# A change to a kernel

A Trainium2 kernel in Tile. Each change is traced through the code before it is run; then its result is given, and at the end why.

## The inputs

From the reference program:

~~~python
D_MODEL = 1024
BATCH = 1
SEQ = 256
DEPTH = 1
N_MIXERS = 2
D_FF = 4 * D_MODEL
EPS = 1e-6
GLA_HEADS = 4
GLA_DK = D_MODEL // 2
GLA_DV = D_MODEL
GLA_HEAD_K = GLA_DK // GLA_HEADS
GLA_HEAD_V = GLA_DV // GLA_HEADS
GLA_GATE_RANK = 16
GLA_GATE_NORM = 16.0
GLA_CHUNK = 64
GLA_IN = 2 * GLA_DK + 2 * GLA_DV + GLA_GATE_RANK
FOX_HEADS = 16
FOX_HEAD_DIM = D_MODEL // FOX_HEADS
FOX_BLOCK = 128
FOX_IN = 3 * D_MODEL + FOX_HEADS + D_MODEL
DEPTH_2 = 2
GRID_W = 64
CTX_LEN = 256
N_MIXERS_2 = 4
HEAD_DIM = 64
ROPE_THETA = 10000.0
NA_HEADS = 16
NA_WIN_H = 8
NA_WIN_W = 16
GQA_HEADS = 16
GQA_KV_HEADS = 4
SWA_HEADS = 16
SWA_KV_HEADS = 2
SWA_WINDOW = 128
Q_BLOCK = 128
LRU_WIDTH = D_MODEL
LRU_BLOCKS = 16
LRU_BLOCK_DIM = LRU_WIDTH // LRU_BLOCKS
CONV_WIDTH = 4
LRU_C = 8.0
FFN_HIDDEN = ((8 * D_MODEL + 2) // 3 + 255) // 256 * 256
N_MOD = 6
MASK_VALUE = -1e30
N_NA_LAYERS = (DEPTH_2 + 3) // N_MIXERS_2
N_GQA_LAYERS = (DEPTH_2 + 2) // N_MIXERS_2
def setup_inputs(seed=0):
    out = dict(first_inputs(seed))
    for name, value in second_inputs(seed + 1).items():
        if name != "x":
            out[name + "_2"] = value
    return out
def setup_inputs(seed=0):
    import zlib
    import numpy as np
    out = dict(_drawn_inputs(seed))
    spreads = {}
    factors = {'norm_mix_2': 8.0,
     'norm_ffn_2': 6.633,
     'norm_final_2': 2.713,
     'na_rpb_2': 8.0,
     'gqa_q_gain_2': 8.0,
     'gqa_k_gain_2': 8.0}
    for name, (base, spread) in spreads.items():
        noise = np.random.default_rng([zlib.crc32(name.encode()), seed]).standard_normal(out[name].shape)
        drawn = base * np.exp(spread * noise) if base else spread * noise
        out[name] = __import__('jax').numpy.asarray(drawn.astype(out[name].dtype))
    for name, factor in factors.items():
        out[name] = (out[name] * factor).astype(out[name].dtype)
    return out
~~~

## The kernel

This version passes the check below. Parts that the changes do not touch are left out, as marked.

~~~python
from contextlib import ExitStack
import numpy as np
import concourse.bass as bass
import concourse.tile as tile
from concourse import mybir
from concourse._compat import with_exitstack
F32 = mybir.dt.float32
F32R = mybir.dt.float32r
BF16 = mybir.dt.bfloat16
U8 = mybir.dt.uint8
AF = mybir.ActivationFunctionType
ALU = mybir.AluOpType
AX = mybir.AxisListType
P = 128
D = 1024
KD = D // P
S = 256
N2 = 2 * S
NT = S // P
EPS = 1e-6
NEG = -3.0e38
NF = 4096 // P
FH = 2816
NFT = FH // P
HALF = NFT // 2
LEVELS = (1, 2, 4, 8, 16, 32, 64)
C_IDENT, C_TRI, C_COS, C_SIN, C_END = 0, 128, 256, 384, 512
# ... lines 28 to 61 left out
UNITS = _units()
SLOT = {s: i for i, s in enumerate(dict.fromkeys(UNITS))}
@with_exitstack
def net(ctx, tc, x, xt, vecs, gk_w, gk_up, gk_b, g_onorm, wst, final_norm, ctx_in, ctx_t, ada, ada_b, cvec,
        norm_final, rpb, q_gain, k_gain, cmat, cmask, out):
    nc = tc.nc
    V, A, G, T = nc.vector, nc.scalar, nc.gpsimd, nc.tensor
    sb = ctx.enter_context(tc.tile_pool(name="sb", bufs=1))
    ps = ctx.enter_context(tc.tile_pool(name="ps", bufs=1, space=bass.MemoryType.PSUM))
    dr = ctx.enter_context(tc.tile_pool(name="dr", bufs=1, space=bass.MemoryType.DRAM))
    ctr = [0]
    def nm(s):
        ctr[0] += 1
        return f"{s}_{ctr[0]}"
    NT2 = 58
    NW = 12
    def t2(shape, dt=F32):
        return sb.tile([P] + shape, dt, tag="t", bufs=NT2, name=nm("t"))
    def p4(shape, dt=F32):
        return sb.tile([P] + shape, dt, tag="w", bufs=NW, name=nm("p"))
    def col(n=8):
        return sb.tile([P, n], F32, tag="c", bufs=40, name=nm("c"))
    def bank(dt=F32):
        return ps.tile([P, 512], dt, tag="bank", bufs=8, name=nm("b"))
    def const(shape, name, dt=F32):
        return sb.tile(shape, dt, name=name)
# ... lines 88 to 99 left out
    def bcast_row(dst, src, lo, n):
        nc.sync.dma_start(out=dst, in_=bass.AP(tensor=src.tensor, offset=src.offset + lo, ap=[[0, P], [1, n]]))
    raws, convs = {}, {}
    wpos = [0, 0, 0]
    cap = [3]
    def w_load(upto):
        while wpos[0] < min(upto, len(UNITS)):
            raw = sb.tile([P, 1024], F32, tag="raw", bufs=5, name=nm("raw"))
            nc.sync.dma_start(out=raw, in_=wst[SLOT[UNITS[wpos[0]]]])
            raws[wpos[0]] = raw
            wpos[0] += 1
    def w_split(upto):
        while wpos[1] < min(upto, len(UNITS)):
            i = wpos[1]
            raw = raws.pop(i)
            n = 512 if UNITS[i][0] == "h" and UNITS[i][1] == "ffn_out0" and (UNITS[i][2] % HALF) == HALF - 1 else 1024
            h = sb.tile([P, 1024], F32R, tag="w", bufs=NW, name=nm("wh"))
            l = sb.tile([P, 1024], F32R, tag="w", bufs=NW, name=nm("wl"))
            A.copy(out=h[:, :n], in_=raw[:, :n])
            V.tensor_tensor(out=l[:, :n], in0=raw[:, :n], in1=h[:, :n], op=ALU.subtract)
            convs[i] = (h, l)
            wpos[1] += 1
    def wnext(kind):
        i = wpos[2]
        assert UNITS[i][:len(kind)] == kind, (UNITS[i], kind)
        wpos[2] += 1
        w_load(max(i + 1, wpos[1]) + 4)
        w_split(i + 1)
        while wpos[1] < len(UNITS) and wpos[1] - wpos[2] + 1 < cap[0]:
            w_load(wpos[1] + 4)
            w_split(wpos[1] + 1)
        return convs.pop(i)
    def mm3(o, lh, ll, rh, rl, first, last):
        T.matmul(o, lhsT=lh, rhs=rh, start=first, stop=False)
        T.matmul(o, lhsT=ll, rhs=rh, start=False, stop=False)
        T.matmul(o, lhsT=lh, rhs=rl, start=False, stop=last)
    def inv_root(o, ms, n, eps=EPS):
        G.tensor_scalar(out=ms, in0=ms, scalar1=eps, scalar2=None, op0=ALU.add)
        G.tensor_tensor(out=o, in0=ms, in1=mhalf[:, 0:n], op=ALU.pow)
    def root_of(ms):
        V.scalar_tensor_tensor(out=ms[:, 2:3], in0=ms[:, 0:1], scalar=EPS, in1=ms[:, 1:2], op0=ALU.add, op1=ALU.add)
        G.tensor_tensor(out=ms[:, 3:4], in0=ms[:, 2:3], in1=mhalf[:, 0:1], op=ALU.pow)
        return ms[:, 3:4]
    def rstd_of(halves):
        junk = [t2([512]), t2([512])]
        ms = col()
        for hf in range(2):
            A.activation(out=junk[hf], in_=halves[hf], func=AF.Square, scale=1.0 / 32.0,
                         accum_out=ms[:, hf:hf + 1])
        return root_of(ms), junk
    def normed(halves):
        r, xn = rstd_of(halves)
        for hf in range(2):
            V.tensor_scalar(out=xn[hf], in0=halves[hf], scalar1=r, scalar2=None, op0=ALU.mult)
        return xn
    def to_T(*args):
        for _ in to_T_steps(*args):
            pass
    def to_T_steps(xns, dst, t0, scale=None, bias=None):
        n = P * len(xns)
        for k in range(KD):
            pt = bank()
            for i, xn in enumerate(xns):
                T.transpose(out=pt[:, i * P:(i + 1) * P], in_=xn[k // 4][:, (k % 4) * P:(k % 4 + 1) * P],
                            identity=ident)
            h, l = dst[k][0][:, t0:t0 + n], dst[k][1][:, t0:t0 + n]
            if scale is None:
                A.copy(out=h, in_=pt[:, :n])
                V.tensor_tensor(out=l, in0=pt[:, :n], in1=h, op=ALU.subtract)
            elif bias is None:
                A.activation(out=h, in_=pt[:, :n], func=AF.Copy, scale=scale[:, k:k + 1])
                V.scalar_tensor_tensor(out=l, in0=pt[:, :n], scalar=scale[:, k:k + 1], in1=h,
                                       op0=ALU.mult, op1=ALU.subtract)
            else:
                r = t2([n])
                if k % 2:
                    A.activation(out=r, in_=pt[:, :n], func=AF.Identity, scale=scale[:, k:k + 1],
                                 bias=bias[:, k:k + 1])
                else:
                    V.tensor_scalar(out=r, in0=pt[:, :n], scalar1=scale[:, k:k + 1], scalar2=bias[:, k:k + 1],
                                    op0=ALU.mult, op1=ALU.add)
                A.copy(out=h, in_=r)
                V.tensor_tensor(out=l, in0=r, in1=h, op=ALU.subtract)
            yield
    def new_T(n=KD):
        ts_ = [t2([2, S], F32R) for _ in range(n)]
        return [(z[:, 0, :], z[:, 1, :]) for z in ts_]
    def new_T2():
        return [(t2([N2], F32R), t2([N2], F32R)) for _ in range(KD)]
    def xs(X, k, t0, n):
        return X[k][0][:, t0:t0 + n], X[k][1][:, t0:t0 + n]
    def mm_f(o, u, X, k, t0, n, first, last):
        h, l = u
        mm3(o, h[:, k * P:(k + 1) * P], l[:, k * P:(k + 1) * P], *xs(X, k, t0, n), first, last)
    def mm_r(acs, u, xp, t, first, last):
        h, l = u
        for hf in range(2):
            c = slice(hf * 512, (hf + 1) * 512)
            mm3(acs[hf], xp[0][:, t * P:(t + 1) * P], xp[1][:, t * P:(t + 1) * P], h[:, c], l[:, c], first, last)
    def mm_h(o, u, j, xp, t, first, last):
        h, l = u
        c = slice(j * 512, (j + 1) * 512)
        mm3(o, xp[0][:, t * P:(t + 1) * P], xp[1][:, t * P:(t + 1) * P], h[:, c], l[:, c], first, last)
# ... lines 203 to 205 left out
    def mod(L, ci, v):
        assert (L, v) in ready
        return modc[(L, ci, v)]
    site = [0]
    def ada_jobs(jobs):
        steps = [(L, v, both, k) for L, v, both in jobs for k in range(KD)]
        loaded = {}
        def load(n):
            if n < len(steps):
                L, v, _, k = steps[n]
                loaded[n] = sb.tile([P, D], F32, tag="ada", bufs=2, name=nm("a"))
                nc.sync.dma_start(out=loaded[n], in_=ada[(L * 6 + v) * KD + k])
        later = []
        def advance():
            for z in list(later):
                if z[0] < site[0]:
                    z[0] = site[0]
                    if next(z[1], "end") == "end":
                        later.remove(z)
# ... lines 225 to 243 left out
    def ada_finish(L, v, n_c):
# ... lines 245 to 251 left out
        if v in (2, 5):
            yield
            for ci in range(n_c):
                grows[(L, ci, v)] = dr.tile([D], F32, name=nm("row"))
# ... lines 256 to 260 left out
    def load_gates(L, v):
        for ci in range(2):
            for half in range(2):
                if (L, ci, v) in grows:
                    gates[(L, ci, v, half)] = t2([512])
                    bcast_row(gates[(L, ci, v, half)], grows[(L, ci, v)], 512 * half, 512)
    def run(gen, n=1):
        for _ in range(n):
            next(gen, None)
    def ada_run(gen, n=1):
        site[0] += 1
        for _ in range(n):
            f = next(gen, None)
        if f is not None:
            f()
# ... lines 276 to 278 left out
    gkT, gkup, gkbias = t2([S]), t2([512]), t2([512])
    in_order = tc.manual_schedule(engines={mybir.EngineType.SP, mybir.EngineType.Activation, mybir.EngineType.DVE})
    in_order.__enter__()
    for n in range(KD // 2):
        nc.sync.dma_start(out=xraw[n], in_=xt[:, 2 * n:2 * n + 2, :])
# ... lines 284 to 287 left out
        for hf in range(2):
# ... lines 289 to 310 left out
    def later_operands():
        for n in range(2):
            mf = t2([4, P])
            m = min(4, len(LEVELS) - 4 * n)
            nc.sync.dma_start(out=mf[:, 0:m, :], in_=cmask[:, 4 * n:4 * n + m, :])
            G.tensor_copy(out=masks[:, 4 * n:4 * n + m, :], in_=mf[:, 0:m, :])
        bcast_row(gon, g_onorm, 0, 256)
    def conditioning():
        nc.sync.dma_start(out=bcol, in_=ada_b)
        for ci in range(2):
            bcast_row(crow[ci], cvec, ci * D, D)
    rx = [col() for _ in range(NT)]
    def norm_factors():
        for t in range(NT):
            r, _ = rstd_of(xin[t])
            G.tensor_copy(out=rx[t][:, 0:1], in_=r)
            G.tensor_tensor(out=rx[t][:, 1:2], in0=r, in1=r, op=ALU.mult)
            G.tensor_scalar(out=rx[t][:, 2:3], in0=r, scalar1=1.0 / 16.0, scalar2=None, op0=ALU.mult)
    qT, kT, bT = [[t2([2, S]) for _ in range(2)] for _ in range(3)]
    las, zs, es = [], [t2([512]) for _ in range(NT)], [t2([512]) for _ in range(NT)]
    def decay_sums(t):
        pb = bank()
        for h in range(4):
            T.matmul(pb[:, h * P:(h + 1) * P], lhsT=las[t][:, h * P:(h + 1) * P], rhs=tri, start=True, stop=True)
        for h in range(2):
            A.copy(out=bT[h][:, :, t * P:(t + 1) * P],
                   in_=pb[:, h * S:(h + 1) * S].rearrange("p (h t) -> p h t", h=2))
    for f in range(8):
# ... lines 339 to 370 left out
        if f == 5:
            later_operands()
            cap[0] = 5
        if f == 7:
            decay_sums(0)
    in_order.__exit__(None, None, None)
    in_order = tc.manual_schedule(engines={mybir.EngineType.Activation})
    in_order.__enter__()
    AT = [t2([4, P]) for _ in range(NT)]
    ATc = t2([4, P])
    ident4 = ident.rearrange("p (o t) -> p o t", o=1).to_broadcast([P, 4, P])
    def level_diag():
        yield
        for t in range(NT):
            pd = bank()
            sl = slice(t * P, (t + 1) * P)
            for h in range(4):
                T.matmul(pd[:, h * P:(h + 1) * P], lhsT=kT[h // 2][:, h % 2, sl], rhs=qT[h // 2][:, h % 2, sl],
                         start=True, stop=True)
            V.tensor_tensor(out=AT[t], in0=pd.rearrange("p (h t) -> p h t", h=4), in1=ident4, op=ALU.mult)
    def level(li):
# ... lines 392 to 408 left out
        for t in range(NT):
            pl = bank()
            for h in range(4):
                o = (h % 2) * S + t * P
                X = xf[h // 2][1][:, o:o + P]
# ... lines 414 to 435 left out
    def core_step():
        if open_:
            run(open_.pop(0))
        if core:
            open_.append(core.pop(0))
            run(open_[-1])
    vtok = []
    ac = [[bank() for _ in range(2)] for _ in range(NT)]
    for k in range(KD):
        u = wnext(("r", "w_in", k))
        for t in range(NT):
            mm_r(ac[t], u, xT[k], t, k == 0, k == KD - 1)
        if k == 0:
            decay_sums(1)
        if k == 2:
            conditioning()
        if k == 5:
            cap[0] = 3
        core_step()
    for t in range(NT):
        d = [t2([512]) for _ in range(2)]
        for hf in range(2):
# ... lines 458 to 463 left out
    def gate_half(hf, between):
        ac = [bank() for _ in range(NT)]
        for kp in range(4):
            u = wnext(("h", "w_in", 2 * kp, 2048 + 512 * hf))
            for j in range(2):
                k = 2 * kp + j
                for t in range(NT):
                    mm_h(ac[t], u, j, xT[k], t, k == 0, k == KD - 1)
            between(kp)
        for t in range(NT):
# ... lines 474 to 481 left out
        for hf in range(2):
# ... lines 483 to 494 left out
    def gated_heads(t, hf):
        for h in (2 * hf, 2 * hf + 1):
            vs = slice((h % 2) * 256, (h % 2 + 1) * 256)
            V.scalar_tensor_tensor(out=ys[t][hf][:, vs], in0=ost[t][hf][:, vs], scalar=sums[t][1][:, h:h + 1],
                                   in1=sg[t][hf][:, vs], op0=ALU.mult, op1=ALU.mult)
    yT = new_T()
    def heads_T(ks):
        for k in ks:
            pt = bank()
            for t in range(NT):
                T.transpose(out=pt[:, t * P:(t + 1) * P], in_=ys[t][k // 4][:, (k % 4) * P:(k % 4 + 1) * P],
                            identity=ident)
            h, l = yT[k]
            A.copy(out=h, in_=pt[:, :S])
            V.tensor_tensor(out=l, in0=pt[:, :S], in1=h, op=ALU.subtract)
# ... lines 510 to 514 left out
    def second(kp):
        if kp == 0:
            for t in range(NT):
                heads_out(t)
            for t in range(NT):
                gated_heads(t, 0)
        if kp == 2:
            heads_T(range(4))
        if kp in (1, 3):
            ada_run(adaA)
    gate_half(1, second)
    in_order.__exit__(None, None, None)
    def residual(res, ac):
        for hf in range(2):
            V.tensor_tensor(out=res[hf], in0=ac[hf], in1=res[hf], op=ALU.add)
    ac = [[bank() for _ in range(2)] for _ in range(NT)]
    late = []
    for k in range(KD):
# ... lines 533 to 536 left out
        if k < KD - 5:
            for t in range(NT):
                mm_r(ac[t], u, yT[k], t, k == 0, False)
        else:
            late.append((k, u))
    heads_T(range(4, KD))
    hT = new_T()
    for t in range(NT):
        for k, u in late:
            if (t, k) == (1, KD - 1):
                to_T([xin[0]], hT, 0, vc[:, V_FFN0, :])
            mm_r(ac[t], u, yT[k], t, False, k == KD - 1)
        residual(xin[t], ac[t])
    late.clear()
    def tok_up(src, us, finish):
        for t in range(NT):
            o = bank()
            for kp in range(4):
                if t == 0:
                    if kp == 3:
                        to_T([xn[1]], src, P, *finish[1:])
                    us.append(wnext(finish[0]))
                for j in range(2):
                    mm_h(o, us[kp], j, src[2 * kp + j], t, kp + j == 0, kp + j == 4)
            yield t, o
    def tok_T(r, t, zs):
        pt = bank()
        for i in range(len(zs)):
            T.transpose(out=pt[:, i * P:(i + 1) * P], in_=r[:, i * P:(i + 1) * P], identity=ident)
        for i, z in enumerate(zs):
            h, l = [y[:, t * P:(t + 1) * P] for y in z]
            A.copy(out=h, in_=pt[:, i * P:(i + 1) * P])
            V.tensor_tensor(out=l, in0=pt[:, i * P:(i + 1) * P], in1=h, op=ALU.subtract)
# ... lines 570 to 572 left out
    for t, o in tok_up(hT, us, (("h", "ff1"), vc[:, V_FFN0, :])):
# ... lines 574 to 576 left out
        toks.append(r)
    us.clear()
    ac = [[bank() for _ in range(2)] for _ in range(NT)]
    for t in range(NT):
        r, _ = rstd_of(xin[t])
        rr.append(col())
        G.tensor_tensor(out=rr[t][:, 0:1], in0=r, in1=r, op=ALU.mult)
    def ctx_tiles():
        ts_ = []
        for t in range(NT):
            c = [t2([512]) for _ in range(2)]
            for hf in range(2):
                nc.sync.dma_start(out=c[hf], in_=ctx_in[t * P:(t + 1) * P, hf * 512:(hf + 1) * 512])
            ts_.append(c)
        return ts_
# ... lines 592 to 614 left out
    def up1():
        u = wnext(("f", "ff1"))
        pu = bank()
        for k in range(KD):
            mm_f(pu[:, :S], u, hT, k, 0, S, k == 0, k == KD - 1)
        r = t2([S])
        A.activation(out=r, in_=pu[:, :S], func=AF.Relu)
        A.activation(out=r, in_=r, func=AF.Square)
        z = t2([2, S], F32R)
        A.copy(out=z[:, 0, :], in_=r)
        V.tensor_tensor(out=z[:, 1, :], in0=r, in1=z[:, 0, :], op=ALU.subtract)
        return z[:, 0, :], z[:, 1, :]
# ... lines 627 to 631 left out
    def na_bias(head):
        if head < 16:
            biases[head] = t2([NT, S])
            nc.sync.dma_start(out=biases[head], in_=rpb[head])
    for f in range(NF):
# ... lines 637 to 640 left out
        for t in range(NT):
            mm_r(ac[t], u, cur, t, f == 0, f == NF - 1)
        if f < 20:
            ada_run(adaA) if f % 4 != 3 else None
        elif f < 28:
            run(adaA, 8)
            ada_run(adaB) if f % 4 != 3 else None
        if f == 16:
# ... lines 649 to 651 left out
        elif f == 20:
            aT = new_T2()
            ctx_T = ctx_parts(rc, mod(0, 1, 1), mod(0, 1, 0))
            run(ctx_T)
        elif f > 20:
            run(ctx_T)
    na_bias(0)
    na_bias(1)
# ... lines 660 to 662 left out
    for hf in range(2):
        bcast_row(fnb[hf], final_norm, 512 * hf, 512)
    for t in range(NT):
        for hf in range(2):
            V.scalar_tensor_tensor(out=lat[t][hf], in0=ac[t][hf], scalar=rr[t][:, 0:1], in1=lat[t][hf],
                                   op0=ALU.mult, op1=ALU.add)
        r, _ = rstd_of(lat[t])
        for hf in range(2):
# ... lines 671 to 674 left out
    def v_half(hf, tiles, units=None, between=None):
        ac = {t: bank() for t in tiles}
        for kp in range(4):
# ... lines 678 to 682 left out
            for j in range(2):
                k = 2 * kp + j
                for t in tiles:
                    mm_h(ac[t], u, j, aT[k], t, k == 0, k == KD - 1)
            if tiles[0] == 0 or hf == 0 and kp < 3:
                ada_run(adaB)
# ... lines 689 to 807 left out
    def staged(units, fill, done):
        live, after = [], []
        for n in range(len(units) + 8):
            if after and next(after[0], "end") == "end":
                after.pop(0)
                if after:
                    next(after[0], None)
            if n < len(units):
                g = units[n]()
                next(g, None)
                live.append((n, g))
            fill(n)
            keep = []
            for m, g in sorted(live, key=lambda z: -z[0]):
                if m == n or next(g, "end") != "end":
                    keep.append((m, g))
                else:
                    after += done(m)
            live = keep
        assert not live
        for g in after:
            run(g, 9)
    for _ in na_proj(0):
        pass
    order = [(pr, e, kind) for pr in range(KD) for e in range(2) for kind in (2, 0, 1)]
    oc_acc = {}
    def oproj_ctx():
        ac = [bank() for _ in range(2)]
        oc_acc[0] = ac
        for kp in range(4):
            u = wnext(("h", "na_o", 2 * kp, 0))
            for j in range(2):
                k = 2 * kp + j
                while oT[k] is None:
                    yield
                for t in range(2):
                    mm_h(ac[t], u, j, oT[k], 2 + t, k == 0, k == KD - 1)
                    yield
    def chain():
        for pr in range(1, KD):
            yield from na_proj(pr)
        yield from oproj_ctx()
    steps = chain()
    run(steps, 5)
    def fill(n):
        if n < len(order):
            run(steps, (n + 1) * 16 // 6 - n * 16 // 6 if n < 40 else 2)
        if n % 6 == 0:
            ada_run(adaB, 100 if n == 36 else 1)
        if n == 42:
            load_gates(0, 2)
    def done(m):
        pr, r = divmod(m, 6)
        return [na_pv(pr)] if r == 5 else []
    staged([lambda z=z: na_unit(*z) for z in order], fill, done)
    def gated(res, acs, L, ci, v, hf):
        tmp = t2([512])
        V.tensor_tensor(out=tmp, in0=acs, in1=gates[(L, ci, v, hf)], op=ALU.mult)
        V.tensor_tensor(out=res[hf], in0=tmp, in1=res[hf], op=ALU.add)
    hc = ctx_tiles()
    run(steps, 100)
    for t in range(2):
        gated(hc[t], oc_acc[0][t], 0, 1, 2, 0)
    def o_half(hf, t0, res, ci, between=None):
        ac = [bank() for _ in range(2)]
        for kp in range(4):
            if kp == 2 and between is not None:
                between()
            u = wnext(("h", "na_o", 2 * kp, 512 * hf))
            for j in range(2):
                k = 2 * kp + j
                for t in range(2):
                    mm_h(ac[t], u, j, oT[k], t0 + t, k == 0, k == KD - 1)
        for t in range(2):
            gated(res[t], ac[t], 0, ci, 2, hf)
# ... lines 883 to 888 left out
    def ffn_act(pa, pg_, n):
        a = t2([n])
        A.activation(out=a, in_=pa[:, :n], func=AF.Silu)
        V.tensor_tensor(out=a, in0=pg_[:, :n], in1=a, op=ALU.mult)
        if n > S:
            h, l = t2([n], F32R), t2([n], F32R)
        else:
            z = t2([2, n], F32R)
            h, l = z[:, 0, :], z[:, 1, :]
        A.copy(out=h, in_=a)
        V.tensor_tensor(out=l, in0=a, in1=h, op=ALU.subtract)
        return h, l
    def ffn_up(L, src, n):
        ps_ = []
        for _ in range(2):
            u = wnext(("f", f"ffn_in{L}"))
            o = bank()
            for k in range(KD):
                mm_f(o[:, :n], u, src, k, 0, n, k == 0, k == KD - 1)
            ps_.append(o)
        return ffn_act(*ps_, n)
    def ffn_up_first(src):
        us, os_ = [], []
        for _ in range(4):
            us.append(wnext(("f", "ffn_in0")))
            os_.append(bank())
            for k in range(KD):
                mm_f(os_[-1][:, S:N2], us[-1], src, k, S, S, k == 0, k == KD - 1)
        to_T(xn, src, 0, mod(0, 0, 4), mod(0, 0, 3))
        z = []
        for n in range(4):
            for k in range(KD):
                mm_f(os_[n][:, 0:S], us[n], src, k, 0, S, k == 0, k == KD - 1)
            if n % 2:
                z.append(ffn_act(*os_[n - 1:n + 1], N2))
        return z
    def ffn_down0(hf, uu, tiles, between=None):
        ac = {t: bank() for t in tiles}
        for f2 in range(0, HALF, 2):
            u = wnext(("h", "ffn_out0"))
            for j in range(min(2, HALF - f2)):
                f = f2 + j
                for t in tiles:
                    mm_h(ac[t], u, j, uu[f], t, f == 0, f == HALF - 1)
            ada_run(adaC)
            if f2 == 4 and between is not None:
                between()
        for t in tiles:
            gated((lat + hc)[t], ac[t], 0, t // 2, 5, hf)
    gq, gkk = const([P, 64], "gq"), const([P, 64], "gkk")
    bcast_row(gq, q_gain, 0, 64)
    bcast_row(gkk, k_gain, 0, 64)
    cs = t2([2 * P])
    nc.sync.dma_start(out=cs, in_=cmat[:, C_COS:])
    tabs = {}
    for name, g in (("q", gq), ("k", gkk)):
        for t in range(NT):
            cg, sg_ = const([P, 64], f"cg{name}{t}"), const([P, 64], f"sg{name}{t}")
            cos = cs[:, 64 * t:64 * t + 64]
            sin = cs[:, P + 64 * t:P + 64 * t + 64]
            G.tensor_tensor(out=cg, in0=cos, in1=g, op=ALU.mult)
            sv, gv, dv = [z.rearrange("p (a b c) -> p a b c", a=2, b=2) for z in (sin, g, sg_)]
            for b in range(2):
                G.tensor_tensor(out=dv[:, :, b, :], in0=sv[:, :, b, :], in1=gv[:, :, 1 - b, :], op=ALU.mult)
            tabs[(name, t)] = (cg, sg_)
    for part in range(2):
        uu = []
        for f in range(HALF):
            if part == 0 and f < 2:
                uu += ffn_up_first(fT) if f == 0 else []
            else:
                uu.append(ffn_up(0, fT, N2))
            ada_run(adaC, 2)
        if part == 0:
            load_gates(0, 5)
            for hf in range(2):
                ffn_down0(hf, uu, (2, 3, 0, 1))
        else:
            for hf in range(2):
                ffn_down0(hf, uu, (2, 3))
            xn = [normed(t) for t in hc]
            ffn_down0(0, uu, (0, 1))
            bT2 = new_T2()
            ada_run(adaC, 100)
            cap[0] = 7
            ffn_down0(1, uu, (0, 1), lambda: to_T(xn, bT2, S, mod(1, 1, 1), mod(1, 1, 0)))
            xn = [normed(t) for t in lat]
    def bc_h(tab, nh):
        return tab.rearrange("p (o d) -> p o d", o=1).to_broadcast([P, nh, 64])
    def roped(y, nh, tab):
        cg, sg_ = tab
        a, b = t2([nh, 64]), t2([nh, 64])
        V.tensor_tensor(out=a, in0=y, in1=bc_h(cg, nh), op=ALU.mult)
        yield
        yv, bv = [z.rearrange("p h (a b c) -> p h a b c", a=2, b=2) for z in (y, b)]
        sv = sg_.rearrange("p (o a b c) -> p o a b c", o=1, a=2, b=2)
        for bb in range(2):
            V.tensor_tensor(out=bv[:, :, :, bb, :], in0=yv[:, :, :, 1 - bb, :],
                            in1=sv[:, :, :, bb, :].to_broadcast([P, nh, 2, 16]), op=ALU.mult)
        yield
        V.tensor_tensor(out=a, in0=a, in1=b, op=ALU.add)
        return a
    kHs = [t2([N2], F32R) for _ in range(4)]
    kLs = [t2([N2], F32R) for _ in range(4)]
    vg = [None] * 4
    kv_units = []
    def kv_steps(ac):
        for kp in range(4):
            if 2 in ac:
                kv_units.append(wnext(("h", "gqa_qkv", 2 * kp, D)))
                u = kv_units[-1]
            else:
                u = kv_units.pop(0)
            for j in range(2):
                k = 2 * kp + j
                for t in ac:
                    mm_h(ac[t], u, j, bT2[k], t, k == 0, k == KD - 1)
                    yield
    def kv_pass(tiles):
        ac = {t: bank() for t in tiles}
        for _ in kv_steps(ac):
            pass
        return ac
    def heads(src, n):
        return src[:, 0:64 * n].rearrange("p (h d) -> p h d", d=64)
    def kv_finish(ac, t):
        sq = t2([4, 64])
        ms, rs = col(), col()
        A.activation(out=sq, in_=heads(ac[t], 4), func=AF.Square, scale=0.125)
        vg[t] = t2([256])
        A.copy(out=vg[t], in_=ac[t][:, 256:512])
        yield
        V.tensor_reduce(out=ms[:, :4], in_=sq, axis=AX.X, op=ALU.add)
        inv_root(rs[:, :4], ms[:, :4], 4)
        if t >= 2:
            y = t2([4, 64])
            V.tensor_tensor(out=y, in0=heads(ac[t], 4), in1=bc_h(gkk, 4), op=ALU.mult)
        else:
            y = yield from roped(heads(ac[t], 4), 4, tabs[("k", t)])
        yield
        V.tensor_tensor(out=y, in0=y, in1=rs[:, :4].rearrange("p (h o) -> p h o", o=1).to_broadcast([P, 4, 64]),
                        op=ALU.mult)
        kd, ke = t2([4, 2, 64], F32R), t2([4, 2, 64], F32R)
        for u in range(2):
            A.copy(out=kd[:, :, u, :], in_=y)
        yield
        V.tensor_tensor(out=ke[:, :, 0, :], in0=y, in1=kd[:, :, 0, :], op=ALU.subtract)
        A.copy(out=ke[:, :, 1, :], in_=ke[:, :, 0, :])
        yield
        yield
        kv_T(t, (kd, ke))
    def kv_T(t, kde):
        pos = ((t + 2) % 4) * P
        for src, dst in zip(kde, (kHs, kLs)):
            pt = bank(F32R)
            for h in range(4):
                T.transpose(out=pt[:, h * P:(h + 1) * P], in_=src[:, h, :, :].rearrange("p u d -> p (u d)"),
                            identity=identr)
            for h in range(4):
                if dst is kHs:
                    A.copy(out=dst[h][:, pos:pos + P], in_=pt[:, h * P:(h + 1) * P])
                else:
                    V.tensor_copy(out=dst[h][:, pos:pos + P], in_=pt[:, h * P:(h + 1) * P])
    def q_proj(hf, ac):
        for kp in range(4):
            u = wnext(("h", "gqa_qkv", 2 * kp, 512 * hf))
            for j in range(2):
                k = 2 * kp + j
                for t in range(2):
                    mm_h(ac[t], u, j, bT2[k], t, k == 0, k == KD - 1)
                    yield
    q1_units = []
    def q_proj1(ac, t):
        for kp in range(4):
            if t == 0:
                q1_units.append(wnext(("h", "gqa_qkv", 2 * kp, 512)))
            for j in range(2):
                k = 2 * kp + j
                mm_h(ac[t], q1_units[kp], j, bT2[k], t, k == 0, k == KD - 1)
                yield
    qst, qf = {}, {}
    def q_finish(hf, ac, t):
        sq = t2([8, 64])
        ms, rs = col(), col()
        qf[(hf, t)] = rs
        A.activation(out=sq, in_=heads(ac[t], 8), func=AF.Square)
        yield
        V.tensor_reduce(out=ms, in_=sq, axis=AX.X, op=ALU.add)
        inv_root(rs, ms, 8, 64 * EPS)
        yield
        y = yield from roped(heads(ac[t], 8), 8, tabs[("q", t)])
        yield
        qds = []
        for j in range(2):
            qd = t2([4, 2, 64], F32R)
            A.copy(out=qd[:, :, 0, :], in_=y[:, 4 * j:4 * j + 4, :])
            qds.append(qd)
        yield
        for j, qd in enumerate(qds):
            V.tensor_tensor(out=qd[:, :, 1, :], in0=y[:, 4 * j:4 * j + 4, :], in1=qd[:, :, 0, :], op=ALU.subtract)
        yield
        yield
        for j, qd in enumerate(qds):
            pt = bank(F32R)
            for h in range(4):
                T.transpose(out=pt[:, h * P:(h + 1) * P], in_=qd[:, h, :, :].rearrange("p u d -> p (u d)"),
                            identity=identr)
            yield
            z = t2([4, P], F32R)
            A.copy(out=z, in_=pt.rearrange("p (h t) -> p h t", h=4))
            qst[(2 * hf + j, t)] = z
    def alternate(gens):
        while gens:
            for g in list(gens):
                if next(g, "end") == "end":
                    gens.remove(g)
                yield
    def beside(front, back):
        for _ in front:
            next(back, None)
    cap[0] = 3
    load_gates(1, 2)
    acx = kv_pass((2, 3))
    to_T(xn, bT2, 0, mod(1, 0, 1), mod(1, 0, 0))
    back = alternate([kv_finish(acx, t) for t in (2, 3)])
    aq = [bank(), bank()]
    beside(q_proj(0, aq), back)
    run(back, 100)
    aq0 = [aq[0], t2([512])]
    A.copy(out=aq0[1], in_=aq[1])
    back = alternate([q_finish(0, aq0, t) for t in range(2)])
    acl = {t: bank() for t in (0, 1)}
    beside(kv_steps(acl), back)
    run(back, 100)
    back = alternate([kv_finish(acl, t) for t in range(2)])
    aq = [bank(), bank()]
    def gqa_chain():
        yield from q_proj1(aq, 0)
        yield from alternate([q_proj1(aq, 1), q_finish(1, aq, 0)])
        q1_units.clear()
        yield from q_finish(1, aq, 1)
        for t, k in [(0, k) for k in range(KD)] + [(1, k) for k in range(KD // 2)]:
            if k == 0:
                oacc.append([bank() for _ in range(2)])
            while (k, t) not in og_done:
                yield
            u = wnext(("r", "gqa_o", k))
            if k >= KD // 2:
                held.append((k, u))
            mm_r(oacc[t], u, og[k], t, k == 0, k == KD - 1)
            if t == 1:
                run(out0)
            yield
        run(out0, 9)
        yield
        yield from to_T_steps([xn[0]], eT, 0, mod(1, 0, 4), mod(1, 0, 3))
    def attn_out(t):
        for hf in range(2):
            gated(lat[t], oacc[t][hf], 1, 0, 2, hf)
            yield
        r, y = rstd_of(lat[t])
        yield
        for hf in range(2):
            V.tensor_scalar(out=y[hf], in0=lat[t][hf], scalar1=r, scalar2=None, op0=ALU.mult)
        xn.append(y)
    oacc, og_done, held = [], set(), []
    out0 = attn_out(0)
    eT = new_T()
    chain_ = gqa_chain()
    for _ in range(11):
        run(chain_)
        run(back, 2)
    run(back, 100)
    og = [None] * KD
    def gqa_unit(head, t):
        kvh = head // 4
        sl = bank()
        q = qst[(kvh, t)][:, head % 4, :]
        T.matmul(sl, lhsT=q, rhs=kHs[kvh], start=True, stop=False)
        T.matmul(sl, lhsT=q, rhs=kLs[kvh], start=False, stop=True)
        yield
        mx = col()
        pl = t2([N2])
        r = qf[(head // 8, t)][:, head % 8:head % 8 + 1]
        V.tensor_reduce(out=mx[:, 0:1], in_=sl, axis=AX.X, op=ALU.max, negate=True)
        G.tensor_tensor(out=mx[:, 1:2], in0=mx[:, 0:1], in1=r, op=ALU.mult)
        yield
        A.activation(out=pl, in_=sl, func=AF.Exp, scale=r, bias=mx[:, 1:2], accum_out=mx[:, 2:3])
        yield
        V.reciprocal(out=mx[:, 3:4], in_=mx[:, 2:3])
        if t == 0 and head % 4 == 1:
            A.activation(out=pl, in_=pl, func=AF.Copy, scale=mx[:, 3:4])
        else:
            V.tensor_scalar(out=pl, in0=pl, scalar1=mx[:, 3:4], scalar2=None, op0=ALU.mult)
        yield
        pt = bank()
        for c in range(4):
            T.transpose(out=pt[:, c * P:(c + 1) * P], in_=pl[:, c * P:(c + 1) * P], identity=ident)
        yield
        probs[head] = t2([4, P])
        A.copy(out=probs[head], in_=pt.rearrange("p (c q) -> p c q", c=4))
    def gqa_pv(hp, t):
        po = bank()
        kvh = hp // 2
        for c in range(4):
            for e in range(2):
                T.matmul(po[e * 64:(e + 1) * 64, 0:P], lhsT=vg[(c + 2) % 4][:, kvh * 64:(kvh + 1) * 64],
                         rhs=probs[2 * hp + e][:, c, :], start=(c == 0), stop=(c == 3))
        del probs[2 * hp], probs[2 * hp + 1]
        yield
        if t == 0:
            z = t2([2, S], F32R)
            og[hp] = (z[:, 0, :], z[:, 1, :])
        o = [z[:, t * P:(t + 1) * P] for z in og[hp]]
        A.copy(out=o[0], in_=po[:, 0:P])
        V.tensor_tensor(out=o[1], in0=po[:, 0:P], in1=o[0], op=ALU.subtract)
        og_done.add((hp, t))
    gorder = [(h, t) for t in range(2) for h in range(16)]
    def qfill(n):
        run(chain_, 3 if n < 16 else 1)
    def qdone(m):
        head, t = gorder[m]
        return [gqa_pv(head // 2, t)] if head % 2 else []
    xn = []
    staged([lambda z=z: gqa_unit(*z) for z in gorder], qfill, qdone)
    run(chain_, 200)
    for ks in (held[:-1], held[-1:]):
        for hf in range(2):
            c = slice(hf * 512, (hf + 1) * 512)
            for k, (h, l) in ks:
                mm3(oacc[1][hf], og[k][0][:, P:S], og[k][1][:, P:S], h[:, c], l[:, c], False, k == KD - 1)
            if k == KD - 1:
                gated(lat[1], oacc[1][hf], 1, 0, 2, hf)
    xn.append(normed(lat[1]))
    load_gates(1, 5)
    nfb = [t2([512]) for _ in range(2)]
    for hf in range(2):
        bcast_row(nfb[hf], norm_final, 512 * hf, 512)
    ups = new_T(2)
    toks = []
    for t, o in tok_up(eT, us, (("g", "ffn_in1"), mod(1, 0, 4), mod(1, 0, 3))):
        r = t2([S])
        A.activation(out=r, in_=o[:, 0:S], func=AF.Silu)
        V.tensor_tensor(out=r, in0=o[:, S:N2], in1=r, op=ALU.mult)
        toks.append(r)
    us.clear()
    tok_T(toks[0], 0, ups)
    up2 = ffn_up(1, eT, S)
    tok_T(toks[1], 1, ups)
    ups.append(up2)
    ac = [[bank() for _ in range(2)] for _ in range(NT)]
    last = []
    for f in range(NFT):
        cur = ups.pop(0)
        if 3 <= f + 2 < NFT:
            ups.append(ffn_up(1, eT, S))
        u = wnext(("r", "ffn_out1", f))
        if f < NFT - 3:
            mm_r(ac[0], u, cur, 0, f == 0, False)
            for hf in range(2):
                mm_h(ac[1][hf], u, hf, cur, 1, f == 0, hf == 1 and f == NFT - 4)
        else:
            last.append((f, u, cur))
    def out_rows(t, lo, n, y):
        nc.sync.dma_start(out=out[t * P:(t + 1) * P, lo:lo + n], in_=y)
    def finish_cols(o, t, hf, lo, n, ms):
        c, g = slice(lo, lo + n), gates[(1, 0, 5, hf)][:, lo:lo + n]
        tmp, y = t2([n]), t2([n])
        V.tensor_tensor(out=tmp, in0=o, in1=g, op=ALU.mult)
        V.tensor_tensor(out=tmp, in0=tmp, in1=lat[t][hf][:, c], op=ALU.add)
        A.activation(out=y, in_=tmp, func=AF.Square, scale=1.0 / 32.0, accum_out=ms)
        z = t2([n])
        V.tensor_tensor(out=z, in0=tmp, in1=nfb[hf][:, c], op=ALU.mult)
        return z
    def last_mms(o, t, c0, n, first):
        for f, (h, l), xp in last:
            mm3(o, xp[0][:, t * P:(t + 1) * P], xp[1][:, t * P:(t + 1) * P], h[:, c0:c0 + n], l[:, c0:c0 + n],
                first and f == NFT - 3, f == NFT - 1)
    ms, zs_ = col(), []
    for hf in range(2):
        last_mms(ac[0][hf], 0, 512 * hf, 512, False)
        zs_.append(finish_cols(ac[0][hf], 0, hf, 0, 512, ms[:, hf:hf + 1]))
    r = root_of(ms)
    for hf in range(2):
        A.activation(out=zs_[hf], in_=zs_[hf], func=AF.Copy, scale=r)
        out_rows(0, 512 * hf, 512, zs_[hf])
    ms, zs_ = col(), []
    for n, (hf, lo, w) in enumerate(((0, 0, 512), (1, 0, 256), (1, 256, 256))):
        o = bank()[:, 0:w] if n else ac[1][0]
        last_mms(o, 1, 512 * hf + lo, w, n > 0)
        if n == 0:
            gated(lat[1], ac[1][1], 1, 0, 5, 1)
        zs_.append(finish_cols(o, 1, hf, lo, w, ms[:, n:n + 1]))
        if n == 1:
            V.scalar_tensor_tensor(out=ms[:, 3:4], in0=ms[:, 0:1], scalar=EPS, in1=ms[:, 1:2], op0=ALU.add, op1=ALU.add)
    V.tensor_tensor(out=ms[:, 2:3], in0=ms[:, 2:3], in1=ms[:, 3:4], op=ALU.add)
    G.tensor_tensor(out=ms[:, 4:5], in0=ms[:, 2:3], in1=mhalf[:, 0:1], op=ALU.pow)
    r = ms[:, 4:5]
    V.tensor_scalar(out=zs_[0], in0=zs_[0], scalar1=r, scalar2=None, op0=ALU.mult)
    out_rows(1, 0, 512, zs_[0])
    for n in (1, 2):
        A.activation(out=zs_[n], in_=zs_[n], func=AF.Copy, scale=r)
        out_rows(1, 256 + 256 * n, 256, zs_[n])
def _constants():
    cm = np.zeros((P, C_END), np.float32)
    cm[:, C_IDENT:C_IDENT + P] = np.eye(P, dtype=np.float32)
    j, i = np.meshgrid(np.arange(P), np.arange(P), indexing="ij")
    cm[:, C_TRI:C_TRI + P] = np.where(j <= i, np.float32(1.0 / 16.0), np.float32(0.0))
    inv = np.float32(1.0) / (np.float32(10000.0) ** (np.arange(0, 32, 2, dtype=np.float32) / np.float32(32)))
    tok = np.arange(S)
    for t in range(NT):
        tt = tok[t * P:(t + 1) * P]
        for a, pos in enumerate((tt // 64, tt % 64)):
            ang = (pos.astype(np.float32)[:, None] * inv.astype(np.float32)).astype(np.float32)
            c, s = np.cos(ang), np.sin(ang)
            o = C_COS + 64 * t + 32 * a
            cm[:, o:o + 16] = c
            cm[:, o + 16:o + 32] = c
            o = C_SIN + 64 * t + 32 * a
            cm[:, o:o + 16] = -s
            cm[:, o + 16:o + 32] = s
    mk = np.zeros((P, len(LEVELS), P), np.float32)
    for n, s in enumerate(LEVELS):
        mk[:, n, :] = (j // (2 * s) == i // (2 * s)) & (j % (2 * s) < s) & (i % (2 * s) >= s)
    return cm, mk
def _biases(rpb):
    p = np.arange(P)
    kc = np.arange(64)
    qc = 63 - p % 64
    start = np.clip(qc - 8, 0, 48)
    inside = (kc[None, :] >= start[:, None]) & (kc[None, :] < start[:, None] + 16)
    dr = (2 * np.arange(NT)[None, :, None] + p[:, None, None] // 64 + 4) + np.arange(4)[None, None, :]
    dc = np.where(inside, p[:, None] % 64 - 48 + kc[None, :], 0)
    idx = dr[:, :, :, None] * 31 + dc[:, None, None, :]
    flat = rpb.reshape(rpb.shape[0], -1)
    b = np.where(inside[None, :, None, None, :], flat[:, np.clip(idx, 0, flat.shape[1] - 1)], np.float32(-1e30))
    return b.reshape(rpb.shape[0], P, NT, S)
def _stream(w):
    a = np.zeros((len(SLOT), P, 1024), np.float32)
    for s, i in SLOT.items():
        m = w[s[1]]
        if s[0] == "f":
            c = s[2]
            a[i].reshape(P, KD, P)[...] = m[:, c:c + P].reshape(KD, P, P).transpose(1, 0, 2)
        elif s[0] == "r":
            a[i] = m[s[2] * P:(s[2] + 1) * P, s[3]:s[3] + 1024]
        elif s[0] == "g":
            k = s[2]
            a[i].reshape(P, 2, 2, 256)[...] = m.reshape(-1, P, 2, FH)[k:k + 2, :, :, :256].transpose(1, 0, 2, 3)
        else:
            k, c = s[2], s[3]
            n = 1 if s[1] == "ffn_out0" and k % HALF == HALF - 1 else 2
            a[i].reshape(P, 2, 512)[:, :n] = m[k * P:(k + n) * P, c:c + 512].reshape(n, P, 512).transpose(1, 0, 2)
    return a
def kernel(**inputs):
    import concourse.bacc as _bacc
    from concourse.bass_utils import run_bass_kernel_spmd as _run
    f = {k: np.asarray(v) for k, v in inputs.items()}
    def cols(v):
        return v.reshape(KD, P).T
    def features(a):
        return a.T.reshape(KD, P, S).transpose(1, 0, 2)
    vecs = np.stack([cols(f["l0_norm_mix"]), cols(f["l0_norm_ffn"]), cols(f["norm_mix_2"][0]),
                     cols(f["norm_mix_2"][1]), cols(f["norm_ffn_2"][0]), cols(f["norm_ffn_2"][1])], axis=1)
    wst = _stream({
        "w_in": f["l0_w_in"], "w_out": f["l0_w_out"], "ff1": f["l0_w_ff1"], "ff2": f["l0_w_ff2"],
        "na_qkv": f["na_w_qkv_2"][0], "na_o": f["na_w_o_2"][0], "ffn_in0": f["ffn_w_in_2"][0],
        "ffn_out0": f["ffn_w_out_2"][0], "gqa_qkv": f["gqa_w_qkv_2"][0], "gqa_o": f["gqa_w_o_2"][0],
        "ffn_in1": f["ffn_w_in_2"][1], "ffn_out1": f["ffn_w_out_2"][1],
    })
    ada = f["ada_w_2"].reshape(2, D, 6, KD, P).transpose(0, 2, 3, 4, 1).reshape(96, P, D)
    ada_b = f["ada_b_2"].reshape(2, 6, KD, P).transpose(3, 0, 1, 2)
    cvec = np.stack([f["c_2"].reshape(-1), f["c_ctx_2"].reshape(-1)])
    gk_w = f["l0_w_in"][:, 3072:3088].reshape(KD, P, 16).transpose(1, 0, 2).reshape(P, KD * 16)
    cm, mk = _constants()
    ins = [
        ("x", f["x"][0]), ("xt", features(f["x"][0])), ("vecs", vecs), ("gk_w", gk_w),
        ("gk_up", f["l0_w_gk_up"]), ("gk_b", f["l0_b_gk"].reshape(-1)),
        ("g_onorm", f["l0_g_onorm"]), ("wst", wst), ("final_norm", f["final_norm"]), ("ctx", f["ctx_2"][0]),
        ("ctxt", features(f["ctx_2"][0])),
        ("ada", ada), ("ada_b", ada_b), ("cvec", cvec), ("norm_final", f["norm_final_2"]),
        ("rpb", _biases(f["na_rpb_2"][0])), ("q_gain", f["gqa_q_gain_2"][0]), ("k_gain", f["gqa_k_gain_2"][0]),
        ("cmat", cm), ("cmask", mk),
    ]
    nc = _bacc.Bacc("TRN2", target_bir_lowering=False, num_devices=1)
    arrays, args = {}, []
    for name, a in ins:
        a = np.ascontiguousarray(a)
        arrays[f"in_{name}_dram"] = a
        args.append(nc.dram_tensor(f"in_{name}_dram", a.shape, mybir.dt.from_np(a.dtype), kind="ExternalInput").ap())
    args.append(nc.dram_tensor("out_0_dram", (S, D), F32, kind="ExternalOutput").ap())
    with tile.TileContext(nc) as tc:
        net(tc, *args)
    r = _run(nc, [arrays], core_ids=[0])
    return r.results[0]["out_0_dram"].reshape(1, S, D)
~~~

## The check

Each version is built for the chip and then run in the instruction-level simulator with its race detector on. The run must end, and the outputs must be finite and agree with the reference within bounds. A version can fail by a data race, a semaphore race, a deadlock, NaN or inf, wrong values, a read of memory that it has not written, or a refusal by the build. The simulator fills memory that was never written with NaN and refuses most reads of bytes that still belong to an earlier tile. Tile gives a tile its slot at its first write; tiles of one tag take their slots in the order in which the code first writes them, while other ready work may be reordered; a deadlock over slots is found when the kernel is built.

## Change 1, to the kernel above

~~~diff
--- before.py
+++ after.py
@@ -1108,25 +1108,34 @@
             next(back, None)
     cap[0] = 3
     load_gates(1, 2)
+    in_order = tc.manual_schedule(engines={mybir.EngineType.PE, mybir.EngineType.Activation, mybir.EngineType.DVE})
+    in_order.__enter__()
     acx = kv_pass((2, 3))
     to_T(xn, bT2, 0, mod(1, 0, 1), mod(1, 0, 0))
     back = alternate([kv_finish(acx, t) for t in (2, 3)])
+    acl = {t: bank() for t in (0, 1)}
+    beside(kv_steps(acl), back)
+    run(back, 100)
+    back = alternate([kv_finish(acl, t) for t in range(2)])
     aq = [bank(), bank()]
     beside(q_proj(0, aq), back)
     run(back, 100)
     aq0 = [aq[0], t2([512])]
     A.copy(out=aq0[1], in_=aq[1])
-    back = alternate([q_finish(0, aq0, t) for t in range(2)])
-    acl = {t: bank() for t in (0, 1)}
-    beside(kv_steps(acl), back)
+    aq = [bank(), bank()]
+    back = q_finish(0, aq0, 0)
+    projs = [q_proj1(aq, t) for t in range(2)]
+    for n in range(10):
+        run(projs[n // 8])
+        if n < 9:
+            run(back)
     run(back, 100)
-    back = alternate([kv_finish(acl, t) for t in range(2)])
-    aq = [bank(), bank()]
-    def gqa_chain():
-        yield from q_proj1(aq, 0)
-        yield from alternate([q_proj1(aq, 1), q_finish(1, aq, 0)])
-        q1_units.clear()
+    def finishes():
+        yield from q_finish(1, aq, 0)
+        yield from q_finish(0, aq0, 1)
+        run(projs[1], 9)
         yield from q_finish(1, aq, 1)
+    def oproj():
         for t, k in [(0, k) for k in range(KD)] + [(1, k) for k in range(KD // 2)]:
             if k == 0:
                 oacc.append([bank() for _ in range(2)])
@@ -1135,12 +1144,12 @@
             u = wnext(("r", "gqa_o", k))
             if k >= KD // 2:
                 held.append((k, u))
-            mm_r(oacc[t], u, og[k], t, k == 0, k == KD - 1)
-            if t == 1:
-                run(out0)
-            yield
+            for hf in range(2):
+                mm_h(oacc[t][hf], u, hf, og[k], t, k == 0, k == KD - 1)
+                if t == 1:
+                    run(out0)
+                yield
         run(out0, 9)
-        yield
         yield from to_T_steps([xn[0]], eT, 0, mod(1, 0, 4), mod(1, 0, 3))
     def attn_out(t):
         for hf in range(2):
@@ -1154,11 +1163,7 @@
     oacc, og_done, held = [], set(), []
     out0 = attn_out(0)
     eT = new_T()
-    chain_ = gqa_chain()
-    for _ in range(11):
-        run(chain_)
-        run(back, 2)
-    run(back, 100)
+    finish_, oproj_ = finishes(), oproj()
     og = [None] * KD
     def gqa_unit(head, t):
         kvh = head // 4
@@ -1202,16 +1207,20 @@
         o = [z[:, t * P:(t + 1) * P] for z in og[hp]]
         A.copy(out=o[0], in_=po[:, 0:P])
         V.tensor_tensor(out=o[1], in0=po[:, 0:P], in1=o[0], op=ALU.subtract)
+        yield
         og_done.add((hp, t))
     gorder = [(h, t) for t in range(2) for h in range(16)]
     def qfill(n):
-        run(chain_, 3 if n < 16 else 1)
+        if n < 6:
+            run(projs[1])
+        run(finish_, 2 if n < 16 else 1)
+        run(oproj_)
     def qdone(m):
         head, t = gorder[m]
         return [gqa_pv(head // 2, t)] if head % 2 else []
     xn = []
     staged([lambda z=z: gqa_unit(*z) for z in gorder], qfill, qdone)
-    run(chain_, 200)
+    run(oproj_, 200)
     for ks in (held[:-1], held[-1:]):
         for hf in range(2):
             c = slice(hf * 512, (hf + 1) * 512)
@@ -1220,6 +1229,7 @@
             if k == KD - 1:
                 gated(lat[1], oacc[1][hf], 1, 0, 2, hf)
     xn.append(normed(lat[1]))
+    in_order.__exit__(None, None, None)
     load_gates(1, 5)
     nfb = [t2([512]) for _ in range(2)]
     for hf in range(2):
~~~

### Trace

1. The hunks, in order.
 - Hunk 1a: opens `tc.manual_schedule` for PE, Activation and DVE, so each of these three engines keeps code order to the matching `__exit__`.
 - Hunk 1b: moves `kv_steps(acl)` ahead of `q_proj(0, aq)`; replaces the alternated finishes by `q_finish(0, aq0, 0)` beside `q_proj1`; adds `finishes()`, which drops `q1_units.clear()`, and `oproj()`. Tags "bank", "t", "w", "c", "raw".
 - Hunk 2: `oproj` emits one half per yield with `mm_h` in place of `mm_r`.
 - Hunk 3: `finish_` and `oproj_` replace `chain_`.
 - Hunk 4: extra `yield` in `gqa_pv`; new `qfill`.
 - Hunk 5: the region closes after `normed(lat[1])`.

2. Names and unit order. `kv_steps(acl)` calls no `wnext`, because 2 is not in `ac`; it pops `kv_units`. The `wnext` sequence is therefore still kv 4, q0 4, q1 4, gqa_o 0..7, then 0..3. `mm_h(oacc[t][hf], u, hf, og[k], ...)` selects columns `hf*512..`, the same operands as `mm_r`. The values agree.

3. Is `qst` filled before use? `q_finish` has ten yields. `finish_` gets two calls per n, so the first finish ends at call 11 (n=5), the second at call 21 (n=10), the third at call 31 (n=15). Head 8 at t=0 needs `qst[(2,0)]` at n=8; t=1 starts at n=16; heads 8..15 of t=1 start at n=24. `projs[1]` takes k=0,1 before `staged` and k=2..7 for n=0..5, ahead of call 21. Every key is written in time.

4. Does the missing `q1_units.clear()` hold slots? `bT2` (16), `kHs`/`kLs` (8), `eT` (8), `yT` (8), `hT` (8) and `aT` (16) come to 64, above `NT2 = 58`, with no printed line dropping them. Slots must therefore come back after the last access, and the list alone holds none.

5. `gqa_pv` cadence. Unit m ends at iteration m+5. Unit 1 ends at 6, so pair 0 does its matmuls at 7, its copies at 8 and its end at 9, where pair 1's matmuls start in the same pass. Pair p starts at 7+2p and is in `og_done` at 9+2p. `oproj` then runs k at n=9+2k and 10+2k: t=0 fills n=9..24, and t=1, k=0 starts at n=25, when pair 8 is marked done.

6. Banks in code order, limit 8. At n=9: three `sl`, one `pt`, one `po`, `aq[1]`, one `q_finish` bank, `oacc[0][0]`: 8. At n=11: two older `sl`, `pt`, `po`, `aq[1]`, two `oacc[0]`, the new `sl`: 8, before `aq[1]` is freed by calls 23 and 24. This fits, provided ACT and DVE can keep advancing to their releasing reads.

7. "w" slots, `NW = 12`, two per unit. The loop `wpos[1] - wpos[2] + 1 < cap[0]` with cap 3 leaves two converted units ahead after each `wnext` from the fourth kv one on. At the last q1 `wnext`: four q1 units plus two ahead make 12. This fits, and q1 is free by n=5.

8. Further along: `if k >= KD // 2: held.append((k, u))` keeps gqa_o 4..7 of t=0, which are read again by `for ks in (held[:-1], held[-1:])` after `staged`. At the `wnext` for t=0, k=7 (n=23): held 4..7 are 8 slots, ahead t1k0 and t1k1 are 4: 12, full.

9. n=25, `wnext` for t1k0. It pops k0; one unit is ahead, so the loop calls `w_split` for t1k2. `A.copy(out=h[:, :n], ...)` is the first write of a thirteenth "w" tile. All 12 are held: 8 by units whose readers come after `staged`, 2 by k1, 2 by k0. Only k0 can go next, and its last reader is the hf=1 matmul at n=26, since hunk 2 puts a `yield` between halves. Under Activation's code order, ACT stands at that copy. DVE stands at `V.tensor_tensor(out=l..., in1=h...)`, which needs the copy.

10. Can PE reach n=26 on its own? Banks when ACT and DVE stop at fill(25): `sl` of units 23, 24, 25 (exp of 23 comes later in iteration 25); `pt` of unit 20 (its copy comes later in iteration 25); `po` of pair 9 (matmuls at the top of 25, copies at 26); `oacc[0]` two (`run(out0)` comes after the split). That is 7. The hf=0 matmul of t1k0 takes `oacc[1][0]`: 8. PE's next instruction in code order is unit 21's transposes into a new `bank()`, a ninth.

11. Who could free a bank? Exp of 23, the `pt` copy of unit 20 and the `po` copy are on ACT behind the stalled copy; `gated(lat[0], oacc[0][0], ...)` is on DVE behind the stalled subtract. So PE waits for a bank from ACT or DVE, both wait for a "w" slot, and that slot waits for PE's hf=1 matmul behind the transposes. A closed cycle, independent of timing. Before the change ACT and DVE were free here, and both halves were emitted together.

12. Remaining places. `EngineType.PE` is a new spelling; PE is TensorE's internal name in the Trainium skill (architecture page), beside the already used `Activation` and `DVE`. Engines and operand memories of the moved instructions are unchanged. The left-out na and level bodies end before this region and hold no slot counted here.

13. Weighing. Values, keys and bank totals hold under free progress; the slot cycle at n=25 is certain once three engines keep code order. The forecast is a deadlock over slots, found at the build before any simulation.

Verdict before the run: it deadlocks (chance of passing: 6 in 100).

### Result

The version deadlocked.

~~~text
DeadlockException: Deadlock detected!
Tile raw_2231_10319 (needed by I-10320, InstDMACopy from kernel.py::108) is waiting for a slot of tag 'raw' of pool 'sb' (bufs=5); all of that tag's slots are held by raw_2152_10015, raw_2167_10073, raw_2182_10131, raw_2198_10190, raw_2214_10253.
Tile wh_2199_10192 (needed by I-10194, InstTensorCopy from kernel.py::118) is waiting for a slot of tag 'w' of pool 'sb' (bufs=12); all of that tag's slots are held by wh_2104_9829, wh_2123_9901, wh_2138_9959, wh_2153_10017, wh_2168_10075, wh_2183_10133, wl_2105_9830, wl_2124_9902, wl_2139_9960, wl_2154_10018, wl_2169_10076, wl_2184_10134.
Tile b_2204_10209 (needed by I-10210, InstMatmult from kernel.py::1191) is waiting for a slot of tag 'bank' of pool 'ps' (bufs=8); all of that tag's slots are held by b_2008_9484, b_2009_9485, b_2181_10128, b_2189_10156, b_2192_10169, b_2194_10176, b_2195_10185, b_2196_10188.
If the tiles on a line above must be live at the same time, raise bufs= for their tag or give some of them another tag.
  line 1390, in kernel: with tile.TileContext(nc) as tc:
~~~

## Trying a fix

Steps 9 to 11 found it: `wh_2199` is the t1k2 split, the twelve "w" holders are `gqa_o` 4..7 plus t1k0 and t1k1, and `b_2204` holds unit 21's transposes (line 1191). The repair must delay that split past the second half of t1k0.

~~~diff
--- before.py
+++ after.py
@@ -1140,4 +1140,5 @@
             if k == 0:
                 oacc.append([bank() for _ in range(2)])
+                cap[0] = 3 - t
             while (k, t) not in og_done:
                 yield
@@ -1231,4 +1232,5 @@
     xn.append(normed(lat[1]))
     in_order.__exit__(None, None, None)
+    cap[0] = 3
     load_gates(1, 5)
     nfb = [t2([512]) for _ in range(2)]
~~~

With cap 2 from t1k0 on, n=25 splits nothing; the splits at n=27, 29 and 31 each follow the hf=1 matmul at n=26, 28 and 30 that frees two "w" slots, so the peak is 12. Banks reach 8 at the first half of t1k0, then `run(out0)` frees one. The remaining risk is a later "t" or "c" count over tiles in left-out lines, since PE, ACT and DVE have not been scheduled past n=25 yet; it looks small. Chance of passing: 84 in 100.

The patched version passed the check.

The patched version passed the check; it was not run on a chip. The patch cures the fault by spacing the splits and gives up one converted unit of lookahead from t1k0 until `cap[0] = 3`, whose restoring line no run tested alone. Two wordings need correcting. `b_2204` holds nothing yet: unit 21's transposes wait for its slot. "must delay that split" is too strong: raising `NW` from 12 to 14 would also break this cycle, if SBUF has room; that was not run.

## Why change 1 failed

The deciding rule, from the code and the message: a slot returns only after its tile's last access, here a reader, and an engine kept in code order cannot pass a stalled instruction to reach that reader. Before the change `mm_r` emitted both halves together, and at this place PE, ACT and DVE were not held to code order, so other ready work could free the banks and the weight slots.

On a chip. The build stops while the instructions are being ordered, so no program exists and nothing reaches a chip.

The trace in hindsight. Steps 8 to 11 decided it, and they hold: the message bears out their slot and bank counts, and the patched version passed with the lookahead reduced from t=1's first `wnext`.

Step 4's doubt is settled too: no q1 unit is among the holders, so the dropped `q1_units.clear()` held nothing here, and the patched version passed without it. Step 10's question whether PE could reach the hf=1 matmul is settled by the message. No deciding step rested on left-out lines.

To carry over. When a change forces code order on several engines, or spreads a weight unit's readers where such an order holds, count the prefetch tag at the tightest fetch, including units held for later. Then check that the reader freeing the next slot precedes, in its engine's order, anything needing a resource the stalled engines release.
